# Layer-0 FFN: later start of the quartered products, ada-column loads and steps redistributed, weight splits held back around the lead product

A Trainium2 kernel in Tile, reviewed for correctness before it was run.

## The reference

~~~python
import jax, jax.numpy as jnp
from jax import lax
import numpy as np
D_MODEL = 1024
BATCH = 1
SEQ = 512
DEPTH = 2
GRID_W = 64
CTX_LEN = 256
EPS = 1e-6
FOURIER_HEADS = 4
FOURIER_HEAD_DIM = D_MODEL // 8
FOURIER_WIDTH = FOURIER_HEADS * FOURIER_HEAD_DIM
HEAD_DIM = 64
N_Q_HEADS = (D_MODEL // 2) // HEAD_DIM
N_KV_HEADS = 2
GQA_GROUP = N_Q_HEADS // N_KV_HEADS
ATTN_WIDTH = N_Q_HEADS * HEAD_DIM
KV_WIDTH = N_KV_HEADS * HEAD_DIM
Q_END = FOURIER_WIDTH + ATTN_WIDTH
IN_WIDTH = Q_END + 2 * KV_WIDTH
MIX_WIDTH = FOURIER_WIDTH + ATTN_WIDTH
WINDOW = 128
BLOCK = 128
ROPE_THETA = 10000.0
POOL_WINDOWS = (2, 4, 8, 16)
POOL_GROUP = D_MODEL // len(POOL_WINDOWS)
FFN_HIDDEN = ((-(-8 * D_MODEL // 3)) + 255) // 256 * 256
N_EVEN = (DEPTH + 1) // 2
N_ODD = DEPTH // 2
kernel_name = "hybrid_fourier_window_pool_dit"
def rms_norm(x, g):
    xf = x.astype(jnp.float32)
    y = xf * lax.rsqrt(jnp.mean(xf * xf, axis=-1, keepdims=True) + EPS)
    return (y * g.astype(jnp.float32)).astype(x.dtype)
def ada_mod(cond, w, b):
    m = jax.nn.silu(cond) @ w + b
    return jnp.split(m[..., None, :], 6, axis=-1)
def modulate(h, shift, scale):
    return h * (1 + scale) + shift
def axial_rope_tables(n_tokens):
    rows = n_tokens // GRID_W
    row = jnp.repeat(jnp.arange(rows, dtype=jnp.float32), GRID_W)
    col = jnp.tile(jnp.arange(GRID_W, dtype=jnp.float32), rows)
    n_freq = HEAD_DIM // 4
    inv = ROPE_THETA ** (-jnp.arange(n_freq, dtype=jnp.float32) / n_freq)
    ang = jnp.concatenate([row[:, None] * inv[None], col[:, None] * inv[None]], axis=-1)
    return jnp.cos(ang), jnp.sin(ang)
def apply_rope(x, cos, sin):
    xf = x.astype(jnp.float32).reshape(*x.shape[:-1], HEAD_DIM // 2, 2)
    x1, x2 = xf[..., 0], xf[..., 1]
    c, s = cos[:, None, :], sin[:, None, :]
    out = jnp.stack([x1 * c - x2 * s, x1 * s + x2 * c], axis=-1).reshape(x.shape)
    return out.astype(x.dtype)
def fourier_mix(u):
    B, N, _ = u.shape
    uh = u.astype(jnp.float32).reshape(B, N, FOURIER_HEADS, FOURIER_HEAD_DIM)
    y = jnp.fft.fftn(uh, axes=(1, 3), norm='ortho').real
    return y.reshape(B, N, FOURIER_WIDTH).astype(u.dtype)
def sink_logits(sink, lead_shape):
    s = sink.astype(jnp.float32).reshape(1, N_KV_HEADS, GQA_GROUP, 1, 1)
    return jnp.broadcast_to(s, lead_shape + (1,))
def window_attention(q, k, v, k_ctx, v_ctx, sink):
    B, S = q.shape[:2]
    L = k_ctx.shape[1]
    nb = S // BLOCK
    scale = HEAD_DIM ** -0.5
    pad = ((0, 0), (BLOCK, BLOCK), (0, 0), (0, 0))
    kp, vp = jnp.pad(k, pad), jnp.pad(v, pad)
    qb = q.reshape(B, nb, BLOCK, N_KV_HEADS, GQA_GROUP, HEAD_DIM).transpose(1, 0, 2, 3, 4, 5)
    def one_block(args):
        i, q_i = args
        start = i * BLOCK
        k_i = lax.dynamic_slice_in_dim(kp, start, 3 * BLOCK, axis=1)
        v_i = lax.dynamic_slice_in_dim(vp, start, 3 * BLOCK, axis=1)
        qpos = start + jnp.arange(BLOCK)
        kpos = start - BLOCK + jnp.arange(3 * BLOCK)
        valid = (jnp.abs(kpos[None, :] - qpos[:, None]) <= WINDOW) & (kpos[None, :] >= 0) & (kpos[None, :] < S)
        s_win = jnp.einsum('bqkgd,bjkd->bkgqj', q_i, k_i).astype(jnp.float32) * scale
        s_win = jnp.where(valid[None, None, None], s_win, -jnp.inf)
        s_ctx = jnp.einsum('bqkgd,bckd->bkgqc', q_i, k_ctx).astype(jnp.float32) * scale
        logits = jnp.concatenate([s_win, s_ctx, sink_logits(sink, s_win.shape[:-1])], axis=-1)
        p = jax.nn.softmax(logits, axis=-1)
        p_win = p[..., :3 * BLOCK].astype(v.dtype)
        p_ctx = p[..., 3 * BLOCK:3 * BLOCK + L].astype(v.dtype)
        return (jnp.einsum('bkgqj,bjkd->bqkgd', p_win, v_i)
                + jnp.einsum('bkgqc,bckd->bqkgd', p_ctx, v_ctx))
    o = lax.map(one_block, (jnp.arange(nb), qb))
    return o.transpose(1, 0, 2, 3, 4, 5).reshape(B, S, ATTN_WIDTH)
def context_attention(q_c, k_c, v_c, sink):
    B, L = q_c.shape[:2]
    qg = q_c.reshape(B, L, N_KV_HEADS, GQA_GROUP, HEAD_DIM)
    s = jnp.einsum('bqkgd,bckd->bkgqc', qg, k_c).astype(jnp.float32) * HEAD_DIM ** -0.5
    p = jax.nn.softmax(jnp.concatenate([s, sink_logits(sink, s.shape[:-1])], axis=-1), axis=-1)
    p = p[..., :L].astype(v_c.dtype)
    return jnp.einsum('bkgqc,bckd->bqkgd', p, v_c).reshape(B, L, ATTN_WIDTH)
def even_mixer(xn, xcn, w_in, w_out, sink, cos, sin, with_ctx_out):
    B, S, _ = xn.shape
    L = xcn.shape[1]
    proj = xn @ w_in
    f_in = proj[..., :FOURIER_WIDTH]
    q = proj[..., FOURIER_WIDTH:Q_END].reshape(B, S, N_Q_HEADS, HEAD_DIM)
    k = proj[..., Q_END:Q_END + KV_WIDTH].reshape(B, S, N_KV_HEADS, HEAD_DIM)
    v = proj[..., Q_END + KV_WIDTH:].reshape(B, S, N_KV_HEADS, HEAD_DIM)
    q = apply_rope(q, cos, sin)
    k = apply_rope(k, cos, sin)
    kv_c = xcn @ w_in[:, Q_END:]
    k_c = kv_c[..., :KV_WIDTH].reshape(B, L, N_KV_HEADS, HEAD_DIM)
    v_c = kv_c[..., KV_WIDTH:].reshape(B, L, N_KV_HEADS, HEAD_DIM)
    attn = window_attention(q, k, v, k_c, v_c, sink)
    y = jnp.concatenate([fourier_mix(f_in), attn], axis=-1) @ w_out
    if not with_ctx_out:
        return y, None
    fq_c = xcn @ w_in[:, :Q_END]
    f_c = fq_c[..., :FOURIER_WIDTH]
    q_c = fq_c[..., FOURIER_WIDTH:].reshape(B, L, N_Q_HEADS, HEAD_DIM)
    attn_c = context_attention(q_c, k_c, v_c, sink)
    y_c = jnp.concatenate([fourier_mix(f_c), attn_c], axis=-1) @ w_out
    return y, y_c
def pool_mix(h, w_pool, scale):
    B, N, _ = h.shape
    hf = h.astype(jnp.float32)
    csum = jnp.pad(jnp.cumsum(hf, axis=1), ((0, 0), (1, 0), (0, 0)))
    t = np.arange(N)
    outs = []
    for g, w in enumerate(POOL_WINDOWS):
        lo = np.clip(t - w // 2, 0, N)
        hi = np.clip(t + w // 2, 0, N)
        sl = slice(g * POOL_GROUP, (g + 1) * POOL_GROUP)
        cg = csum[..., sl]
        count = jnp.asarray(hi - lo, dtype=jnp.float32)[None, :, None]
        outs.append((cg[:, hi] - cg[:, lo]) / count - hf[..., sl])
    y = jnp.stack(outs, axis=2).astype(h.dtype)
    y = jnp.einsum('bngc,gcd->bngd', y, w_pool).reshape(B, N, D_MODEL)
    return y * scale
def swiglu(h, w1, w3, w2):
    return (jax.nn.silu(h @ w1) * (h @ w3)) @ w2
def setup_inputs(seed: int = 0) -> dict:
    key = jax.random.key(seed)
    ks = jax.random.split(key, 18)
    f32 = jnp.float32
    def nrm(k, shape, s=1.0):
        return s * jax.random.normal(k, shape, f32)
    return {
        'x': nrm(ks[0], (BATCH, SEQ, D_MODEL)),
        'c': nrm(ks[1], (BATCH, D_MODEL)),
        'ctx': nrm(ks[2], (BATCH, CTX_LEN, D_MODEL)),
        'c_ctx': nrm(ks[3], (D_MODEL,)),
        'ada_w': nrm(ks[4], (DEPTH, D_MODEL, 6 * D_MODEL), 0.5 * D_MODEL ** -0.5),
        'ada_b': nrm(ks[5], (DEPTH, 6 * D_MODEL), 0.02),
        'norm_mix_g': 1.0 + nrm(ks[6], (DEPTH, D_MODEL), 0.05),
        'norm_ffn_g': 1.0 + nrm(ks[7], (DEPTH, D_MODEL), 0.05),
        'mix_in_w': nrm(ks[8], (N_EVEN, D_MODEL, IN_WIDTH), D_MODEL ** -0.5),
        'mix_out_w': nrm(ks[9], (N_EVEN, MIX_WIDTH, D_MODEL), MIX_WIDTH ** -0.5),
        'attn_sink': nrm(ks[10], (N_EVEN, N_Q_HEADS), 0.5),
        'pool_w': nrm(ks[11], (N_ODD, len(POOL_WINDOWS), POOL_GROUP, POOL_GROUP), POOL_GROUP ** -0.5),
        'pool_scale': 1.0 + nrm(ks[12], (N_ODD, D_MODEL), 0.1),
        'ffn_w1': nrm(ks[13], (DEPTH, D_MODEL, FFN_HIDDEN), D_MODEL ** -0.5),
        'ffn_w3': nrm(ks[14], (DEPTH, D_MODEL, FFN_HIDDEN), D_MODEL ** -0.5),
        'ffn_w2': nrm(ks[15], (DEPTH, FFN_HIDDEN, D_MODEL), FFN_HIDDEN ** -0.5),
        'final_g': 1.0 + nrm(ks[16], (D_MODEL,), 0.05),
    }
def reference(x, c, ctx, c_ctx, ada_w, ada_b, norm_mix_g, norm_ffn_g, mix_in_w, mix_out_w,
              attn_sink, pool_w, pool_scale, ffn_w1, ffn_w3, ffn_w2, final_g):
    n_tokens = x.shape[1]
    cos, sin = axial_rope_tables(n_tokens)
    last_ctx_reader = max(range(0, DEPTH, 2))
    h, hc = x, ctx
    for layer in range(DEPTH):
        sh1, sc1, g1, sh2, sc2, g2 = ada_mod(c, ada_w[layer], ada_b[layer])
        update_ctx = layer < last_ctx_reader
        need_ctx_in = update_ctx or (layer % 2 == 0 and layer <= last_ctx_reader)
        if need_ctx_in:
            csh1, csc1, cg1, csh2, csc2, cg2 = ada_mod(c_ctx, ada_w[layer], ada_b[layer])
            xcn = modulate(rms_norm(hc, norm_mix_g[layer]), csh1, csc1)
        xn = modulate(rms_norm(h, norm_mix_g[layer]), sh1, sc1)
        j = layer // 2
        if layer % 2 == 0:
            y, y_c = even_mixer(xn, xcn, mix_in_w[j], mix_out_w[j], attn_sink[j], cos, sin, update_ctx)
        else:
            y = pool_mix(xn, pool_w[j], pool_scale[j])
            y_c = pool_mix(xcn, pool_w[j], pool_scale[j]) if update_ctx else None
        h = h + g1 * y
        hn = modulate(rms_norm(h, norm_ffn_g[layer]), sh2, sc2)
        h = h + g2 * swiglu(hn, ffn_w1[layer], ffn_w3[layer], ffn_w2[layer])
        if update_ctx:
            hc = hc + cg1 * y_c
            hcn = modulate(rms_norm(hc, norm_ffn_g[layer]), csh2, csc2)
            hc = hc + cg2 * swiglu(hcn, ffn_w1[layer], ffn_w3[layer], ffn_w2[layer])
    return rms_norm(h, final_g)
_drawn_inputs = setup_inputs
def setup_inputs(seed=0):
    import zlib
    import numpy as np
    out = dict(_drawn_inputs(seed))
    spreads = {}
    factors = {'ctx': 3.798, 'norm_mix_g': 3.625, 'norm_ffn_g': 2.669, 'attn_sink': 8.0}
    for name, (base, spread) in spreads.items():
        noise = np.random.default_rng([zlib.crc32(name.encode()), seed]).standard_normal(out[name].shape)
        drawn = base * np.exp(spread * noise) if base else spread * noise
        out[name] = __import__('jax').numpy.asarray(drawn.astype(out[name].dtype))
    for name, factor in factors.items():
        out[name] = (out[name] * factor).astype(out[name].dtype)
    return out
~~~

## The kernel before

This version passed the check below.

Parts that the change does not touch are left out, as marked.

~~~python
from contextlib import ExitStack
import concourse.bass as bass
import concourse.tile as tile
from concourse import mybir
from concourse.masks import make_identity
from concourse._compat import with_exitstack
F32 = mybir.dt.float32
F32R = mybir.dt.float32r
BF16 = mybir.dt.bfloat16
AF = mybir.ActivationFunctionType
ALU = mybir.AluOpType
AX = mybir.AxisListType
PSUM = bass.MemoryType.PSUM
P = 128
T = 512
L = 256
KT = 8
D = 1024
NHID = 22
GROUPS = [(0, 8), (8, 8), (16, 6)]
QUARTERED = (frozenset(range(6, NHID)), frozenset(range(4, NHID)))
COLUMNS = ((2, 3, 4, 5, 9, 11, 13, 17, 19), (1, 2, 3, 4, 5, 6, 7))
NA = 16
EPS = 1e-6
WINS = (2, 4, 8, 16)
NEG = -1e38
@with_exitstack
def kernel_body(
    ctx: ExitStack,
    tc: tile.TileContext,
    xT: bass.AP,
    cond: bass.AP,
    condR: bass.AP,
    ctxT: bass.AP,
# ... lines 35 to 51 left out
):
    nc = tc.nc
    cp = ctx.enter_context(tc.tile_pool(name="cp", bufs=1))
    wp_ = ctx.enter_context(tc.tile_pool(name="wp", bufs=3))
    pb = ctx.enter_context(tc.tile_pool(name="pb", bufs=2))
    mm = ctx.enter_context(tc.tile_pool(name="mm", bufs=3, space=PSUM))
    fl = ctx.enter_context(tc.tile_pool(name="fl", bufs=1, space=PSUM))
    wide = ExitStack()
    ss = wide.enter_context(tc.tile_pool(name="ss", bufs=2, space=PSUM))
    def act(out, in_, func=AF.Copy, **kw):
        return nc.scalar.activation(out=out, in_=in_, func=func, **kw)
    DVE, ACT, PE, SP = [getattr(mybir.EngineType, e) for e in ("DVE", "Activation", "PE", "SP")]
    def last(engine):
        return next(q for q in reversed(nc.cur_bb.bb.instructions) if q.engine == engine)
    def pinned(engine, f, *a):
        with tc.issue_after(last(engine)):
            f(*a)
    def f32(ap):
        return ap.bitcast(F32)
    def big(name):
        return pb.tile([P, 4, T], F32R, tag="b8", bufs=4, name=name)
    cond_sb = cp.tile([P, KT, 2], F32, name="cond_sb")
    nc.sync.dma_start(out=cond_sb, in_=cond)
    h = cp.tile([P, KT, T], F32, name="h")
    for i, j in ((0, 2), (2, 4), (4, 6), (6, 8)):
        nc.sync.dma_start(out=h[:, i:j, :], in_=xT[:, i:j, :])
    adaB_sb = cp.tile([P, 2, 48], F32, name="adaB_sb")
    g_sb = cp.tile([P, 6, KT], F32, name="g_sb")
    sink_sb = cp.tile([P, 8], F32, name="sink_sb")
    ones = cp.tile([P, P], F32, name="ones")
    nc.vector.memset(ones, 1.0)
    eps = cp.tile([P, 1], F32, name="eps")
    nc.vector.memset(eps, EPS)
    ident = cp.tile([P, P], F32, name="ident")
    make_identity(nc, ident)
    identb = cp.tile([P, P], BF16, name="identb")
    nc.vector.tensor_copy(identb, ident)
    mask_f = wp_.tile([P, 2, P], F32, tag="whi", bufs=3, name="mask_f")
    nc.vector.memset(mask_f, 0.0)
    nc.gpsimd.affine_select(out=mask_f[:, 0, :], in_=mask_f[:, 0, :], pattern=[[1, P]],
                            compare_op=ALU.is_ge, fill=NEG, base=0, channel_multiplier=-1)
    nc.gpsimd.affine_select(out=mask_f[:, 1, :], in_=mask_f[:, 1, :], pattern=[[-1, P]],
                            compare_op=ALU.is_ge, fill=NEG, base=0, channel_multiplier=1)
    mask = cp.tile([P, 2, P], BF16, name="mask")
    nc.vector.tensor_copy(mask, mask_f)
    nsink = cp.tile([P, 8], F32, name="nsink")
    condB = cp.tile([P, D], F32, name="condB")
    def raw_tile(n, name):
        return wp_.tile([P, n], F32, tag="raw", bufs=4, name=name)
    alt = {"pool": None}
    class Stream:
        def __init__(self, units, LD=4, LS=2):
            self.units, self.LD, self.LS, self.raw, self.ready, self.used = units, LD, LS, [], [], 0
            self.whole, self.slots = {i for i, u in enumerate(units) if len(u) > 2}, 0
        def load(self, n):
            while len(self.raw) < min(n, len(self.units)):
                src, m = self.units[len(self.raw)][:2]
                self.raw.append(raw_tile(m, "w_r"))
                nc.sync.dma_start(out=self.raw[-1], in_=src)
        def fill(self, used):
            while len(self.ready) < min(used + self.LS, len(self.units)):
                k = len(self.ready)
                if k in self.whole:
                    break
                self.load(k + 1)
                self.ready.append(self.split(self.raw[k]))
            self.load(used + self.LD)
        def split(self, src):
            n = src.shape[-1]
            hi, lo = self.slots_for(n)
            act(hi, src)
            nc.vector.tensor_tensor(lo, src, f32(hi), op=ALU.subtract)
            return hi, lo
        def take(self, n):
            k = len(self.ready)
            self.load(k + n)
            self.ready += [None] * n
            return self.raw[k:k + n]
        def skip(self, n):
            self.used += n
            self.load(self.used + self.LD)
        def get(self):
            self.used += 1
            self.fill(self.used)
            return self.ready[self.used - 1]
        def peek(self, n):
            self.load(self.used + n + 1)
            return self.raw[self.used + n]
        def slots_for(self, n):
            pool, t = (wp_, "") if alt["pool"] is None or self.slots % 2 == 0 else (alt["pool"], "2")
            self.slots += 1
            return [pool.tile([P, n], F32R, tag=w + t, bufs=3, name=m) for w, m in (("whi", "w_h"), ("wlo", "w_l"))]
    def passes(acc, w, m, start, stop, shared=False):
        (wh, wl), (mh, ml) = w, m
        nc.tensor.matmul(acc, wh, mh, start=start, stop=False, skip_group_check=shared)
        nc.tensor.matmul(acc, wl, mh, start=False, stop=False, skip_group_check=shared)
        nc.tensor.matmul(acc, wh, ml, start=False, stop=stop, skip_group_check=shared)
    def ada_load(src, alloc):
        units = []
        for u in range(4):
            units.append(alloc())
            nc.sync.dma_start(out=units[-1], in_=src[:, 2 * u:2 * u + 2, :].rearrange("p k c -> p (k c)"))
        return units
    def ada_cols(rows, ps2, nt, ncond):
        for t in range(nt):
            nc.tensor.transpose(ps2[:, t * P:(t + 1) * P], rows[:, t * P:(t + 1) * P], ident)
        red = cp.tile([P, nt, ncond], F32, tag=f"adared{nt}", bufs=2, name="red")
# ... lines 159 to 161 left out
    ada = [cp.tile([P, 48], F32, name=f"ada{l}") for l in range(2)]
    class AdaCols:
        def __init__(self, blocks):
            self.tasks = [(l, t) for l, t0 in blocks for t in range(t0, t0 + 8)]
            self.raw, self.done, self.ahead, self.room = [], 0, 1, [lambda: raw_tile(1024, "ada_r")]
        def load(self, n):
            while len(self.raw) < min(n, len(self.tasks)):
                l, t = self.tasks[len(self.raw)]
                self.raw.append(self.room[len(self.raw) % len(self.room)]())
                nc.sync.dma_start(out=self.raw[-1], in_=adaR[48 * l + t])
        def step(self):
            if self.done == len(self.tasks):
                return
            self.load(self.done + 1)
# ... lines 176 to 179 left out
            if t % 8 == 7:
                c = slice(t - 7, t + 1)
                nc.vector.tensor_tensor(ada[l][:, c], ada[l][:, c], adaB_sb[:, l, c], op=ALU.add)
            self.load(self.done + self.ahead)
    class Norm:
        def __init__(self, pool, n, warm_at=1, sq=("tmp", 8, "tmp", 8), eng=None, direct=1, pool_at=()):
            self.pool_at = pool_at
            self.pool, self.n, self.warm_at, self.sq, self.eng = pool, n, warm_at, sq, eng
            self.nacc, self.parts = KT - direct, []
        def add(self, kt, src):
            sq, n = self.sq, self.n
            tag, bufs = sq[:2] if kt else sq[2:]
            s = self.pool.tile([P, n], F32, tag=tag, bufs=bufs, name="sq")
            if kt in self.pool_at:
                nc.gpsimd.tensor_tensor(s, src, src, op=ALU.mult)
            else:
                act(s, src, AF.Square)
            if kt == self.warm_at:
                warm = cp.tile([P, 1], F32, tag="warm", bufs=2, name="warm")
                act(warm, s[:, 0:1], AF.Sqrt)
            if kt == 0 or kt >= self.nacc:
                self.parts.append(s)
            else:
                (self.eng or nc.vector).tensor_tensor(self.parts[0], self.parts[0], s, op=ALU.add)
        def rstd_cols(self, ps=None):
            if ps is None:
                ps = mm.tile([P, 512], F32, tag="mm", name="nrm_ps")
            nb = self.n // P
            for m, src_ in enumerate(self.parts):
                for b in range(nb):
                    nc.tensor.matmul(ps[:, b:b + 1], src_[:, b * P:(b + 1) * P], ones[:, 0:1],
                                     start=(m == 0 and b == 0), stop=(m == len(self.parts) - 1 and b == nb - 1))
            std = cp.tile([P, nb], F32, tag="stdc", bufs=2, name="std")
            act(std, ps[:, 0:nb], AF.Sqrt, scale=1.0 / D, bias=eps)
            rs = cp.tile([P, nb], F32, tag="stdc", bufs=2, name="rs")
            nc.vector.reciprocal(out=rs, in_=std)
            return rs
        def rstd_short(self):
            rs = self.rstd_cols()
            bc = mm.tile([P, 512], F32, tag="mm", name="bc_ps")
            for b in range(self.n // P):
                nc.tensor.matmul(bc[:, b * P:(b + 1) * P], rs[:, b:b + 1].broadcast_to([P, P]), ident, start=True,
                                 stop=True)
            return bc
        def rstd(self, evac=False, banks=None):
            n, nb = self.n, self.n // P
            R = 32 * nb
            ps = banks[0] if banks else mm.tile([P, 512], F32, tag="mm", name="nrm_ps")
# ... lines 228 to 232 left out
            std = cp.tile([P, P], F32, tag="std", bufs=2, name="std")
            act(std[:R], ps[:R, 0:P], AF.Sqrt, scale=1.0 / D, bias=eps[:R])
            rs = cp.tile([P, P], F32, tag="std", bufs=2, name="rs")
            nc.vector.reciprocal(out=rs[:R], in_=std[:R])
            bc = banks[1] if banks else mm.tile([P, 512], F32, tag="mm", name="bc_ps")
# ... lines 238 to 242 left out
            rstd = self.pool.tile([P, n], F32, tag="Uh" if n == T else "gr", bufs=1, name="rstd")
            act(rstd, bc[:, :n])
            return rstd
    class Lead:
# ... lines 247 to 261 left out
        def product(self):
# ... lines 263 to 265 left out
            self.hp = ss.tile([P, 1024], F32, tag="s", name="h_ps")
# ... lines 267 to 271 left out
            ps = mm.tile([P, 512], F32, tag="mm", name="sh_ps")
            for m in range(2):
                nc.tensor.matmul(ps[:, m:m + 1], self.wb[m], ones[:, 0:1], start=True, stop=True)
            b = cp.tile([P, 2], F32, tag="lb", bufs=1, name="lb")
# ... lines 276 to 292 left out
    def norm_apply(pool, src, n, rstd, A, B, hi, lo, late=None, u=None):
        if u is None:
            u = pool.tile([P, n], F32, tag="tmp", bufs=8, name="nrm_u")
# ... lines 296 to 304 left out
    def scale_cols(l, t0, gi, name):
        a = cp.tile([P, KT], F32, name=name)
# ... lines 307 to 321 left out
    with ExitStack() as es:
        pa = es.enter_context(tc.tile_pool(name="pa", bufs=1))
        pt = es.enter_context(tc.tile_pool(name="pt", bufs=2))
        def sl(name, n=512, dt=F32, tag="tmp", bufs=8):
            return pt.tile([P, n], dt, tag=tag, bufs=bufs, name=name)
# ... lines 327 to 329 left out
        warm = cp.tile([P, 1], F32, tag="warm", bufs=2, name="warm")
        act(warm, condS[:, 0, 0:1], AF.Sqrt, scale=0.0)
        nx = Norm(pt, T, warm_at=None, direct=3, pool_at=(1, 4))
        for k in range(KT):
            nx.add(k, h[:, k, :])
        xn = []
        s1 = ss.tile([P, 1024], F32, tag="s", name="s_kv")
        s2 = ss.tile([P, 1024], F32, tag="s", name="s_cx")
        rstd_x = nx.rstd(evac=True)
        ctx_sb = [sl("ctx_sb", tag="ft", bufs=4) for _ in range(4)]
        ctx_v = [ctx_sb[k // 2][:, (k % 2) * L:(k % 2 + 1) * L] for k in range(KT)]
        XH, XL = [[big(n) for _ in range(2)] for n in ("XH", "XL")]
        perm_sb = pa.tile([P, P], F32, name="perm_sb")
# ... lines 343 to 345 left out
        def unit():
            nu[0] += 1
            return raw_tile(512, "ada_q") if nu[0] % 3 == 0 else sl("ada_q", tag="q", bufs=8)
        adau = []
        def ada_rows(units, ps, n):
            for u, r in enumerate(units):
                for k in range(2):
                    kt = 2 * u + k
# ... lines 354 to 361 left out
        def mod_cols(kt, rows):
            red = ada_cols(rows, misc[:, 256:512], 2, 2)
            m = cp.tile([P, 2, 2], F32, name=f"mcol{kt}")
            b = adaB_sb[:, 0, kt:kt + 9:8]
            nc.vector.tensor_tensor(m, red, b.unsqueeze(2).broadcast_to([P, 2, 2]), op=ALU.add)
            a = cp.tile([P, 2], F32, name=f"acol{kt}")
# ... lines 368 to 380 left out
        def split_w(kt):
            raw = war[kt]
            wh = wp_.tile([P, 512], F32R, tag="whi", bufs=3, name="wa_h")
            act(wh, raw[:, 0:512])
            wl = wp_.tile([P, 512], F32R, tag="wlo", bufs=3, name="wa_l")
# ... lines 386 to 397 left out
        def project_x(kt, tiles):
            wh, wl, kh, kl = wsp[kt]
            for j in tiles:
                if j < 2:
                    w = (kh[:, j * P:(j + 1) * P], kl[:, j * P:(j + 1) * P])
                else:
                    w = (wh[:, (j - 2) * P:(j - 1) * P], wl[:, (j - 2) * P:(j - 1) * P])
                passes(accs[j], w, xn[kt], kt == 0, kt == KT - 1)
# ... lines 406 to 412 left out
        def project_ctx(kt):
            for j in range(2):
                c0 = (kt % 2) * 256 + j * P
                w = [t[:, c0:c0 + P] for t in wkv[kt // 2]]
                passes(s2[:, j * L:(j + 1) * L], w, cn[kt], kt == 0 and j == 0, kt == KT - 1 and j == 1)
        dh, dl = [], []
        def dft_constants():
            for c0, n in ((0, 772), (772, 774)):
                dr = raw_tile(n, "dft_r")
                nc.sync.dma_start(out=dr, in_=dft[:, c0:c0 + n])
                a = sl("dh", n=774, dt=F32R, tag="d3", bufs=8)
                act(a[:, :n], dr)
                b = sl("dl", n=774, dt=F32R, tag="d3", bufs=8)
                nc.vector.tensor_tensor(b[:, :n], dr, f32(a[:, :n]), op=ALU.subtract)
                dh.append(a)
                dl.append(b)
        acol = AdaCols([(0, 8 * k) for k in range(2, 6)])
        for kt in range(3):
            load_kt(kt)
        r0 = last(ACT)
        with tc.issue_after(nx.summed):
            rows = mod_rows(0)
        mod_cols(0, rows)
        a0 = last(DVE)
        prep_x(0)
        with tc.issue_after(a0), tc.issue_after(r0):
            split_w(0)
        split_w(1)
        accs = [s1[:, 0:512], s1[:, 512:1024]]
        accs += [mm.tile([P, 512], F32, tag="mm", name=f"q_ps{j}") for j in range(3)]
        accs.append(fl.tile([P, 512], F32, tag="fl", name="q_ps3"))
        rows = mod_rows(1)
        for kt in range(KT):
# ... lines 446 to 469 left out
            if kt == 6:
                Ct = sl("Ct", tag="Uh", bufs=1)
                nc.sync.dma_start(out=Ct, in_=rope[:, P:P + 512])
                rstd_c = ncx.rstd(evac=True, banks=(misc[:, 0:128], misc[:, 256:512]))
                for k in range(3):
                    prep_ctx(k)
                dft_constants()
                ws.fill(0)
        KH = [sl(f"KH{i}", n=774, dt=F32R, tag="d3", bufs=8) for i in range(2)]
        KL = [sl(f"KL{i}", n=774, dt=F32R, tag="d3", bufs=8) for i in range(2)]
        QS = [sl(f"QS{i}", dt=F32R, tag="q", bufs=8) for i in range(8)]
        VS = pa.tile([P, 6, 2, 64], F32, name="VS")
# ... lines 482 to 485 left out
        def swap(r0, sw):
            nc.tensor.matmul(sw, perm_sb, r0, start=True, stop=True)
            t1 = sl("r_t1")
            nc.gpsimd.tensor_tensor(t1, r0, Ct, op=ALU.mult)
# ... lines 490 to 515 left out
        k0 = take(s1[:, 0:512], s1[:, 0:512])
        q3 = take(qps[3], None)
        vt = [sl("vt"), sl("vt", n=L)]
        for k in range(2):
# ... lines 520 to 536 left out
        CD, SD = dcon(0, 0, P), dcon(0, P, P)
        CE = [dcon(0, 256 + 258 * i, 258) for i in range(2)]
        SO = [dcon(1, 258 * i, 258) for i in range(2)]
        RW = dcon(1, 516, 258, rows=2)
        us = []
        def fourier_in(i):
            w = ws.get()
            fp = fl.tile([P, 512], F32, tag="fl", name="f_ps")
# ... lines 545 to 551 left out
        def fourier_dft(i):
            f = us[i]
            U = sl("U", n=514, tag="ft", bufs=4)
# ... lines 555 to 563 left out
            gp = fl.tile([P, 512], F32, tag="fl", name="g_ps")
# ... lines 565 to 572 left out
            ep = fl.tile([P, 512], F32, tag="fl", name="e_ps")
# ... lines 574 to 585 left out
            op = fl.tile([P, 512], F32, tag="fl", name="o_ps")
# ... lines 587 to 597 left out
        def scores(i, jp, s_, st):
# ... lines 599 to 604 left out
            sp = ss.tile([P, 1024], F32, tag="s", name="s_ps")
# ... lines 606 to 609 left out
            for mi, (b, which) in enumerate(masks):
                c = lo_ + (b - b0) * P
                nc.tensor.matmul(sp[:, c:c + P], identb, mask[:, which, :], start=False,
                                 stop=(mi == len(masks) - 1))
            mx = sl("mx", n=1, tag="mx", bufs=4)
            nc.vector.tensor_reduce(out=mx, in_=sp[:, lo_:hi_], op=ALU.max, axis=AX.X)
            nc.vector.tensor_scalar(nm[:, c1:c1 + 1], mx, -0.125, nsink[:, 4 * kv + j:4 * kv + j + 1],
                                    op0=ALU.mult, op1=ALU.min)
            p = sl("p", n=640, tag="p", bufs=10)
            act(p[:, :hi_ - lo_], sp[:, lo_:hi_], AF.Exp, scale=0.125, bias=nm[:, c1:c1 + 1],
# ... lines 620 to 632 left out
        def attn_out(i, jp, st):
            kbs = blocks(i) + [4, 5]
            N = len(kbs)
            nm, sm, Ps = st
            def turn(n):
                tp = mm.tile([P, 512], F32, tag="mm", name="t_ps")
# ... lines 639 to 643 left out
            ops = mm.tile([P, 512], F32, tag="mm", name="pv_ps")
            th = turn(0)
            r4 = recip(jp, nm, sm)
            for n in range(N):
                nxt = turn(n + 1) if n + 1 < N else None
                for kv in range(2):
                    nc.tensor.matmul(ops[64 * kv:64 * kv + 64, 0:256], VS[:, kbs[n], kv, :],
# ... lines 651 to 655 left out
            for j in range(2):
                for kv in range(2):
                    c = 2 * kv + j
                    nc.tensor.matmul(rp[64 * kv:64 * kv + 64, j * P:(j + 1) * P],
                                     r4[:, c:c + 1].broadcast_to([P, 64]), ident, start=True, stop=True,
                                     tile_position=(0, 64 * kv))
            rb = sl("rb")[:, 0:256]
# ... lines 663 to 670 left out
        def mix_part(dt, half, mh, ml):
            w = ws.get()
            acc = (fl if half == 0 else mm).tile([P, 512], F32, tag="fl" if half == 0 else "mm", name="mo_ps")
            for k in range(4):
# ... lines 675 to 690 left out
        def run(gen, n):
            for _ in range(n):
                next(gen, None)
        def stats():
            return sl("nm", n=4, tag="nm", bufs=4), sl("sm", n=4, tag="sm", bufs=4), [None] * 4
        run(f_in, 4)
        kc = s2[:, 0:256]
# ... lines 698 to 703 left out
        vp = ss.tile([P, 1024], F32, tag="s", name="v_ps")
        values(0, vt[0], vp[:, 0:512])
        values(4, vt[1], vp[:, 512:768])
        run(f_in, 4)
        units = [(i, jp) for i in range(4) for jp in range(2)]
        st = stats()
        for s_ in range(4):
            scores(0, 0, s_, st)
            if s_ == 0:
                q2 = swap(*q2)
                split_q(1, rot(*q1))
            if s_ == 1:
                q3 = swap(q3[0], mm.tile([P, 512], F32, tag="mm", name="sw_ps"))
            if s_ > 1:
                split_q(s_, rot(*(q2, q3)[s_ - 2]))
            run(f_in, 3)
        ADA, DFT, MIX = (3, 5, 5, 5, 4, 4, 3, 3), (0, 5, 5, 6, 0, 0, 0, 0), (0, 0, 0, 0, 9, 9, 8, 6)
        def fill(u, n, N):
            def due(c):
                return c[u] * (n + 1) // N - c[u] * n // N
            if u == 0:
                run(f_in, 2)
            run(f_dft, due(DFT))
            run(f_mix, due(MIX))
            for _ in range(due(ADA)):
                pinned(DVE, acol.step)
        for u, (i, jp) in enumerate(units):
            out = attn_out(i, jp, st)
            if u < 7:
                st = stats()
            for n in range(len(blocks(i)) + 2):
                if u < 7 and n < 4:
                    scores(*units[u + 1], n, st)
                next(out)
                fill(u, n, len(blocks(i)) + 2)
            if u == 0:
                run(f_in, 32)
                YH, YL, OH, OL = [big(n) for n in ("YH", "YL", "OH", "OL")]
            for _ in out:
                pass
        run(f_mix, 32)
        while acol.done < len(acol.tasks):
            acol.step()
        nrm = Norm(pt, T, eng=nc.gpsimd, direct=2)
        Af = scale_cols(0, 32, 2, "Af0")
        lead = Lead(0, Af, lambda kt, m: sl("hA", n=(512, 640)[m], dt=F32R, tag="qp"[m], bufs=(8, 10)[m])[:, 0:512],
                    sl("wb", tag="g", bufs=2))
        for dt in range(KT):
            for _ in mix_part(dt, 1, OH, OL):
                pass
            nrm.add(dt, h[:, dt, :])
            lead.add(dt)
        rstd = nrm.rstd()
        lead.product()
    pf = ctx.enter_context(tc.tile_pool(name="pf", bufs=2))
    stage = ExitStack()
    pq = bh = bl = None
    alt["pool"] = pf
    def sf(name, n=512, dt=F32, tag="tmp", bufs=6):
        return pf.tile([P, n], dt, tag=tag, bufs=bufs, name=name)
    def ada_home():
        return pf.tile([P, 1024], F32, tag="adar", bufs=2, name="ada_r")
    acol1 = AdaCols([(1, 8 * k) for k in range(6)])
    acol1.room, acol1.ahead = [ada_home], 2
    class Quarters:
        def __init__(self, pool, l, hn, us):
            self.pool, self.hn, self.us = pool, hn, us
            self.B = ada[l][:, 24:32]
            self.dB = cp.tile([P, 4], F32, name="dB")
            nc.vector.tensor_tensor(self.dB, self.B[:, 4:8], self.B[:, 0:4], op=ALU.subtract)
            self.t, self.f, self.ahead, self.work = {}, {}, [], []
        def pieces(self):
            for n in (3, 1, 2, 4):
                f = self.f[n] = self.pool.tile([P, 4, 256], F32, tag="s", bufs=2, name="t_f")
                for k in range(4):
                    ua, ub, o = self.us[k], self.us[k + 4], f[:, k, :]
                    if n == 1:
                        nc.vector.tensor_tensor(o, ua[:, 256:512], ua[:, 0:256], op=ALU.subtract)
                    else:
                        src = ub[:, 0:256] if n == 4 else ub[:, 256:512]
                        other = ua[:, 256:512] if n == 3 else self.f[n // 2][:, k, :]
                        sc = self.dB[:, k:k + 1] if n == 3 else self.B[:, 4 + k:5 + k]
                        nc.vector.scalar_tensor_tensor(out=o, in0=src, scalar=sc, in1=other, op0=ALU.add,
                                                       op1=ALU.subtract)
                hi = self.pool.tile([P, 4, 256], F32R, tag="t", bufs=8, name="t_h")
                act(hi, f)
                lo = self.pool.tile([P, 4, 256], F32R, tag="t", bufs=8, name="t_l")
# ... lines 791 to 798 left out
        def prepare(self):
            d1, d3 = [u[0] for u in ws.units[len(ws.ready):len(ws.ready) + 2]]
            r1, r3 = ws.take(2)
            n = dict(a1=self.low(*ws.slots_for(1024), r1, d1))
            self.ahead.append(n)
            yield
            s12 = self.pool.tile([P, 1024], F32, tag="s", bufs=2, name="s_f")
            nc.vector.tensor_tensor(s12[:, 0:512], r3[:, 0:512], r3[:, 512:1024], op=ALU.add)
            nc.vector.tensor_tensor(s12[:, 512:1024], s12[:, 0:512], r1[:, 0:512], op=ALU.subtract)
            n["s12"] = ws.split(s12)
            yield
            s34 = self.pool.tile([P, 1024], F32, tag="s", bufs=2, name="s_f")
            nc.vector.tensor_tensor(s34[:, 0:512], r1[:, 0:512], r3[:, 0:512], op=ALU.subtract)
            nc.vector.tensor_tensor(s34[:, 512:1024], r1[:, 512:1024], s12[:, 512:1024], op=ALU.subtract)
            hi, lo = [self.pool.tile([P, 512], F32R, tag="a22" + t, bufs=2, name="w_" + t) for t in "hl"]
            n["a22"] = self.low(hi, lo, r3[:, 512:1024], d3[:, 512:1024])
            n["s34"] = ws.split(s34)
            yield
        def step(self, i):
            if i == 0:
                self.work.append(self.prepare())
# ... lines 820 to 822 left out
        def moving(self, n, k):
            if n[0] == "t":
                return [x[:, k, :] for x in self.t[int(n[1])]]
            kt, c = k + (4 if n[1] == "2" else 0), slice(0, 256) if n[2] == "1" else slice(256, 512)
            return [x[:, c] for x in self.hn[kt]]
        def product(self, acc, w, c0, m, start=False):
            for k in range(4):
                s_ = slice(c0 + k * P, c0 + k * P + P)
                passes(acc, [x[:, s_] for x in w], self.moving(m, k), start and k == 0, k == 3, True)
        def run(self, left):
            w = self.ahead.pop(0)
            ws.skip(2)
            r = [self.ps.tile([P, 256], F32, tag=f"q{q}", bufs=1, name="h_ps") for q in range(4)]
            x, y, si, c = sf("x"), sf("y"), sf("si"), sf("c_q")
            q0, q1 = slice(0, 256), slice(256, 512)
            self.product(r[0], w["a1"], 0, "b11", start=True)
            act(x[:, q0], r[0])
            if left > 0:
                self.step(1)
            else:
                ws.fill(ws.used)
            self.product(r[2], w["s12"], 0, "t1", start=True)
            self.product(r[1], w["s12"], 512, "t2", start=True)
            nc.vector.tensor_tensor(x[:, q1], x[:, q0], r[1], op=ALU.add)
            nc.vector.tensor_tensor(y[:, q0], x[:, q1], r[2], op=ALU.add)
            self.product(r[0], w["a1"], 512, "b21")
            act(si[:, q0], r[0], AF.Silu)
            self.product(r[3], w["s34"], 0, "t3", start=True)
            nc.vector.tensor_tensor(c[:, q1], y[:, q0], r[3], op=ALU.add)
            if left > 0:
                self.step(2)
            if left > 1:
                self.step(0)
            self.product(r[2], w["s34"], 512, "b22")
            nc.vector.tensor_tensor(y[:, q1], x[:, q1], r[2], op=ALU.add)
# ... lines 858 to 863 left out
    def ffn(l, rstd, A, lead, each=None, then=None):
        nonlocal ss
        phase = ExitStack()
        pool = phase.enter_context(tc.tile_pool(name="pt8", bufs=1, reuse_waits="tile"))
        nrm = Norm(pf, T, sq=("tmp", 6, "tmp", 6))
        hn, late, us = [], [], []
        quartered = sorted(QUARTERED[l])
        for kt in range(KT):
            if kt % 4 == 0:
                HH, HL = big("hnh"), big("hnl")
            hh, hl = HH[:, kt % 4, :], HL[:, kt % 4, :]
            us.append(sf("nrm_u", tag="a", bufs=NA) if quartered else None)
            late.append(norm_apply(pf, h[:, kt, :], T, rstd, A[:, kt:kt + 1], ada[l][:, 24 + kt:25 + kt], hh, hl,
                                   late[-1] if late else (lambda: None), us[-1]))
            hn.append((hh, hl))
        late[-1]()
        if quartered:
            quarters = Quarters(pool, l, hn, us)
            pieces = quarters.pieces()
        order, narrow = ExitStack(), ExitStack()
        if quartered:
            order.enter_context(tc.manual_schedule(engines={PE, SP}))
        for gi, (j0, nj) in enumerate(GROUPS):
            a = []
            for j in range(j0, j0 + nj):
                if j == 0:
                    av = lead.result(rstd, sf)
                elif j in quartered:
                    if j == quartered[0]:
                        wide.close()
                        quarters.ps = narrow.enter_context(tc.tile_pool(name="sq", bufs=1, space=PSUM,
                                                                        reuse_waits="tile"))
                    av = quarters.run(j0 + nj - 1 - j)
                else:
                    wA, wB = ws.get(), ws.get()
                    hp = ss.tile([P, 1024], F32, tag="s", name="h_ps")
                    for kt in range(KT):
                        s_ = slice(kt * P, (kt + 1) * P)
                        for m, w in enumerate((wA, wB)):
                            passes(hp[:, m * 512:(m + 1) * 512], (w[0][:, s_], w[1][:, s_]), hn[kt], kt == 0,
                                   kt == KT - 1)
                    si = sf("si")
                    act(si, hp[:, 0:512], AF.Silu)
                    av = sf("av")
                    nc.vector.tensor_tensor(av, si, hp[:, 512:1024], op=ALU.mult)
                ah, al = sf("ah", dt=F32R, tag="a", bufs=NA), sf("al", dt=F32R, tag="a", bufs=NA)
                act(ah, av)
                nc.vector.tensor_tensor(al, av, f32(ah), op=ALU.subtract)
                a.append((ah, al))
                if quartered and j < quartered[0]:
                    for _ in range((0, 1, 2, 1, 0, 0)[j]):
                        next(pieces)
                    if j + 1 == quartered[0]:
                        for i in (0, 1, 2, 0):
                            quarters.step(i)
                if j in COLUMNS[l]:
                    pinned(DVE, acol1.step)
            if gi == len(GROUPS) - 1:
                phase.close()
                if then:
                    then()
            for dt in range(KT):
                wh, wl = ws.get()
                if j0 + nj in quartered and dt >= KT - 3:
                    for i in ((0,), (1,), (2, 0))[dt - KT + 3]:
                        quarters.step(i)
                acc = mm.tile([P, 512], F32, tag="mm", name="w2_ps")
                for j in range(nj):
                    s_ = slice(j * P, (j + 1) * P)
                    passes(acc, (wh[:, s_], wl[:, s_]), a[j], j == 0, j == nj - 1)
                nc.vector.scalar_tensor_tensor(out=h[:, dt, :], in0=acc, scalar=ada[l][:, 40 + dt:41 + dt],
                                               in1=h[:, dt, :], op0=ALU.mult, op1=ALU.add)
                if l == 0:
                    early = gi < 2 and dt < KT - 3
                    acol1.room = [ada_home] + early * [lambda: pool.tile([P, 1024], F32, tag="s", bufs=2, name="ada_r")]
                    acol1.ahead = 2 + early
                    for _ in range(2 if early else gi < 2 or dt < 6):
                        pinned(DVE, acol1.step)
                if gi == len(GROUPS) - 1:
                    nrm.add(dt, h[:, dt, :])
                    if each:
                        each(dt)
        order.close()
        if quartered:
            narrow.close()
            ss = wide.enter_context(tc.tile_pool(name="ss", bufs=2, space=PSUM, reuse_waits="tile"))
        return nrm
    xs, A1, PX = [], [], []
    def pool_stage():
        nonlocal pq, bh, bl
        pq = stage.enter_context(tc.tile_pool(name="pq", bufs=1, reuse_waits="tile"))
        bh = pq.tile([P, 4, 536], F32R, tag="bh", bufs=1, name="bh")
        bl = pq.tile([P, 4, 40], F32R, tag="bl", bufs=1, name="bl")
# ... lines 957 to 963 left out
    def pool_shift(u):
        raw = ws.peek(2)
        w = sf("wsh")
        for q in range(2):
            s_ = w[:, q * 256:q * 256 + 256]
            for k in range(2):
                kt = 4 * u + 2 * q + k
                b, r = ada[1][:, kt:kt + 1], raw[:, q * 512 + k * 256:q * 512 + k * 256 + 256]
                if k == 0:
                    nc.vector.tensor_scalar_mul(s_, r, b)
                else:
                    nc.vector.scalar_tensor_tensor(out=s_, in0=r, scalar=b, in1=s_, op0=ALU.mult, op1=ALU.add)
        shift.append(w)
# ... lines 977 to 989 left out
    G1 = cp.tile([P, KT], F32, name="G1")
# ... lines 991 to 993 left out
    def pool_z(g):
        if g % 2 == 0:
            pw.append(ws.get())
        wph, wpl = pw[-1]
        zp = ss.tile([P, 1024], F32, tag="s", name="z_ps")
        zs = []
        for half in range(2):
# ... lines 1001 to 1007 left out
            zh, zl = [pq.tile([P, 512], F32R, tag="z", bufs=10, name=n) for n in ("zh", "zl")]
# ... lines 1009 to 1018 left out
    def pool_band(g, zs):
        for t in range(2):
            dt = 2 * g + t
            acc = mm.tile([P, 512], F32, tag="mm", name="pl_ps")
            for b, t0, t1, o0, e0, eo in spans:
                zh, zl = [z_[:, (b % 2) * 256 + t * P:(b % 2) * 256 + t * P + P] for z_ in zs[b // 2]]
                bm = bh[:, g, o0:o0 + t1 - t0]
                nc.tensor.matmul(acc[:, t0:t1], zh, bm, start=(b == 0), stop=False)
                if b in (0, 3):
                    nc.tensor.matmul(acc[:, e0:e0 + 8], zh, bl[:, g, eo:eo + 8], start=False, stop=False)
                nc.tensor.matmul(acc[:, t0:t1], zl, bm, start=False, stop=(b == 2))
            nc.vector.scalar_tensor_tensor(out=h[:, dt, :], in0=acc, scalar=G1[:, dt:dt + 1],
                                           in1=h[:, dt, :], op0=ALU.mult, op1=ALU.add)
            nrm.add(dt, h[:, dt, :])
            lead.add(dt)
    Af1 = scale_cols(1, 32, 3, "Af1")
    lead = Lead(1, Af1, lambda kt, m: sf("hA", dt=F32R, tag="a", bufs=NA), sf("wb", n=2 * P, tag="wb", bufs=1))
    for u in range(2):
        ps = mm.tile([P, 512], F32, tag="mm", name="wsh_ps")
        nc.tensor.matmul(ps, ones, shift[u], start=True, stop=True)
        shift[u] = pq.tile([P, 512], F32, tag="shift", bufs=2, name="shift")
        act(shift[u], ps)
    zg = pool_z(0)
    for g in range(4):
        zn = pool_z(g + 1) if g < 3 else None
        pool_band(g, zg)
        zg = zn
# ... lines 1046 to 1122 left out
def kernel(**inputs):
# ... lines 1124 to 1131 left out
    for name, a in host.items():
        arrays[f"in_{name}_dram"] = a
        args.append(nc.dram_tensor(f"in_{name}_dram", a.shape, _mybir.dt.from_np(a.dtype), kind="ExternalInput").ap())
    args.append(nc.dram_tensor("out_0_dram", (KT, P, T), _mybir.dt.from_np(_np.dtype("float32")),
# ... lines 1136 to 1142 left out
~~~

## The change

The change computes hidden tiles 6 to 9 of the layer-0 FFN with the plain product and starts the quartered product at tile 10. It moves the last layer-0 ada block out of the attention phase and finishes every layer-1 ada column inside the layer-0 FFN, through one helper, `columns`, that borrows the idle "s" buffers of the FFN pool for extra prefetch. Splits of the next weights are held back during the lead product and resumed in the norm loop. The `pf` pool now waits per tile when it takes over old memory.

~~~diff
--- before.py
+++ after.py
@@ -17,10 +17,10 @@
 KT = 8
 D = 1024
 NHID = 22
 GROUPS = [(0, 8), (8, 8), (16, 6)]
-QUARTERED = (frozenset(range(6, NHID)), frozenset(range(4, NHID)))
-COLUMNS = ((2, 3, 4, 5, 9, 11, 13, 17, 19), (1, 2, 3, 4, 5, 6, 7))
+QUARTERED = (frozenset(range(10, NHID)), frozenset(range(4, NHID)))
+COLUMNS = {2: 1, 3: 2, 4: 4, 5: 4, 6: 4, 7: 4, 8: 4, 9: 2}
 NA = 16
 EPS = 1e-6
 WINS = (2, 4, 8, 16)
 NEG = -1e38
@@ -101,16 +101,16 @@
     alt = {"pool": None}
     class Stream:
         def __init__(self, units, LD=4, LS=2):
             self.units, self.LD, self.LS, self.raw, self.ready, self.used = units, LD, LS, [], [], 0
-            self.whole, self.slots = {i for i, u in enumerate(units) if len(u) > 2}, 0
+            self.whole, self.slots, self.hold = {i for i, u in enumerate(units) if len(u) > 2}, 0, False
         def load(self, n):
             while len(self.raw) < min(n, len(self.units)):
                 src, m = self.units[len(self.raw)][:2]
                 self.raw.append(raw_tile(m, "w_r"))
                 nc.sync.dma_start(out=self.raw[-1], in_=src)
         def fill(self, used):
-            while len(self.ready) < min(used + self.LS, len(self.units)):
+            while not self.hold and len(self.ready) < min(used + self.LS, len(self.units)):
                 k = len(self.ready)
                 if k in self.whole:
                     break
                 self.load(k + 1)
@@ -425,9 +425,9 @@
                 b = sl("dl", n=774, dt=F32R, tag="d3", bufs=8)
                 nc.vector.tensor_tensor(b[:, :n], dr, f32(a[:, :n]), op=ALU.subtract)
                 dh.append(a)
                 dl.append(b)
-        acol = AdaCols([(0, 8 * k) for k in range(2, 6)])
+        acol = AdaCols([(0, 8 * k) for k in range(2, 5)])
         for kt in range(3):
             load_kt(kt)
         r0 = last(ACT)
         with tc.issue_after(nx.summed):
@@ -716,9 +716,9 @@
                 q3 = swap(q3[0], mm.tile([P, 512], F32, tag="mm", name="sw_ps"))
             if s_ > 1:
                 split_q(s_, rot(*(q2, q3)[s_ - 2]))
             run(f_in, 3)
-        ADA, DFT, MIX = (3, 5, 5, 5, 4, 4, 3, 3), (0, 5, 5, 6, 0, 0, 0, 0), (0, 0, 0, 0, 9, 9, 8, 6)
+        ADA, DFT, MIX = (2, 2, 2, 2, 4, 4, 4, 4), (0, 5, 5, 6, 0, 0, 0, 0), (0, 0, 0, 0, 9, 9, 8, 6)
         def fill(u, n, N):
             def due(c):
                 return c[u] * (n + 1) // N - c[u] * n // N
             if u == 0:
@@ -753,19 +753,25 @@
                 pass
             nrm.add(dt, h[:, dt, :])
             lead.add(dt)
         rstd = nrm.rstd()
+        ws.hold = True
         lead.product()
-    pf = ctx.enter_context(tc.tile_pool(name="pf", bufs=2))
+        ws.hold = False
+    pf = ctx.enter_context(tc.tile_pool(name="pf", bufs=2, reuse_waits="tile"))
     stage = ExitStack()
     pq = bh = bl = None
     alt["pool"] = pf
     def sf(name, n=512, dt=F32, tag="tmp", bufs=6):
         return pf.tile([P, n], dt, tag=tag, bufs=bufs, name=name)
     def ada_home():
         return pf.tile([P, 1024], F32, tag="adar", bufs=2, name="ada_r")
-    acol1 = AdaCols([(1, 8 * k) for k in range(6)])
-    acol1.room, acol1.ahead = [ada_home], 2
+    acol1 = AdaCols([(0, 40)] + [(1, 8 * k) for k in range(6)])
+    def columns(n, more):
+        acol1.room = [ada_home] + [lambda: more.tile([P, 1024], F32, tag="s", bufs=2, name="ada_r")] * (more is not None)
+        acol1.ahead = 2 * len(acol1.room) - (more is not None)
+        for _ in range(n):
+            pinned(DVE, acol1.step)
     class Quarters:
         def __init__(self, pool, l, hn, us):
             self.pool, self.hn, self.us = pool, hn, us
             self.B = ada[l][:, 24:32]
@@ -874,8 +880,10 @@
             hh, hl = HH[:, kt % 4, :], HL[:, kt % 4, :]
             us.append(sf("nrm_u", tag="a", bufs=NA) if quartered else None)
             late.append(norm_apply(pf, h[:, kt, :], T, rstd, A[:, kt:kt + 1], ada[l][:, 24 + kt:25 + kt], hh, hl,
                                    late[-1] if late else (lambda: None), us[-1]))
+            if kt == 2:
+                ws.fill(ws.used)
             hn.append((hh, hl))
         late[-1]()
         if quartered:
             quarters = Quarters(pool, l, hn, us)
@@ -910,15 +918,15 @@
                 act(ah, av)
                 nc.vector.tensor_tensor(al, av, f32(ah), op=ALU.subtract)
                 a.append((ah, al))
                 if quartered and j < quartered[0]:
-                    for _ in range((0, 1, 2, 1, 0, 0)[j]):
+                    for _ in range((0, 1, 2, 1)[j] if j < 4 else 0):
                         next(pieces)
                     if j + 1 == quartered[0]:
                         for i in (0, 1, 2, 0):
                             quarters.step(i)
-                if j in COLUMNS[l]:
-                    pinned(DVE, acol1.step)
+                if l == 0 and j in COLUMNS:
+                    columns(COLUMNS[j], pool if 3 < j < 9 else None)
             if gi == len(GROUPS) - 1:
                 phase.close()
                 if then:
                     then()
@@ -933,13 +941,9 @@
                     passes(acc, (wh[:, s_], wl[:, s_]), a[j], j == 0, j == nj - 1)
                 nc.vector.scalar_tensor_tensor(out=h[:, dt, :], in0=acc, scalar=ada[l][:, 40 + dt:41 + dt],
                                                in1=h[:, dt, :], op0=ALU.mult, op1=ALU.add)
                 if l == 0:
-                    early = gi < 2 and dt < KT - 3
-                    acol1.room = [ada_home] + early * [lambda: pool.tile([P, 1024], F32, tag="s", bufs=2, name="ada_r")]
-                    acol1.ahead = 2 + early
-                    for _ in range(2 if early else gi < 2 or dt < 6):
-                        pinned(DVE, acol1.step)
+                    columns((2 - dt // 6, 2 - (dt > 2), dt < 6)[gi], pool if gi < 2 and dt < KT - 3 else None)
                 if gi == len(GROUPS) - 1:
                     nrm.add(dt, h[:, dt, :])
                     if each:
                         each(dt)
~~~

## The check

The check is the build for the chip, then a run in the instruction-level simulator with its race detector on. The run must end, and the outputs must be finite and agree with the reference within bounds. The ways it can end:

A. it passes
B. a data race: two accesses to the same memory (SBUF, PSUM or DRAM) that nothing orders, a PSUM bank conflict among them
C. a semaphore race: a wait that different increments can meet, or an increment or clear that is not ordered with a wait and can change what the wait sees
D. deadlock or hang: instructions wait on each other for ever, whether the build finds the cycle, the simulator stops, or the run times out
E. NaN or inf turns up in an output or on the way
F. wrong values: finite, but they differ from the reference by more than the check allows
G. a read of memory that was never written or still holds another tile's data, or an access out of bounds
H. the build refuses the kernel: no space, an operand or instruction that the hardware rules do not allow, or a check of the builder such as low-precision accumulation
I. the chip stops the program with an error

## The review, before the run

**Ada counts.** `acol` now has 24 tasks, and `ADA` sums to 24. Units 0–3 give 2+2+2+2 = 8 steps, so gate block 16 with its bias add is complete before `MIX` starts at unit 4. `acol1` has 56 tasks. The steps are 19 (j=2..7), 14 (group 0), 6 (j=8, 9), 11 (group 1) and 6 (group 2), which is 56 exactly. Block (0,40) ends at j=5, before the first w2 accumulation reads `ada[l][:, 40+dt]`. The layer-1 blocks are written before the code shown reads them. Safe.

**`ws.hold`.** The last `mix_part` leaves two split units ready. If `lead.product()` takes the usual two, neither `get` runs past `ready`. Meanwhile `load(used + LD)` leaves four unsplit raws in four "raw" slots. Nothing else needs that tag until `ws.fill(ws.used)` at `kt == 2` splits two. In layer 1 that call should do nothing. Safe.

**Stream position.** At j=9 `fill` breaks on the first whole unit, so `len(ws.ready)` is the first unit of tile 10, as `prepare` expects. Group 0 now skips the late `quarters.step` calls because 8 is not in `quartered`. Safe.

**PSUM and tag "a".** `ss` serves j=8 and 9 and closes at j=10 before `sq` opens. `pieces` still ends at j=3, so the eight `nrm_u` tiles are free for j=4. Safe.

**`reuse_waits="tile"` on `pf`.** Other pools already use it in the same way. Low risk.

**Tag "s" of `pt8`, two slots.** This is the place to trust least. It serves `t_f`, `s12`, `s34`, the ada prefetch up to dt=4 in groups 0 and 1, and now also the ada prefetch at j=4..8. With two rooms, odd indices go to "s" and `ahead` is 3.

- After group 0, dt=7: done 33, loaded 35. Raws 33 and 34 are in "adar".
- j=8, `columns(4, pool)`, allocates 35(s), 36, 37(s), 38, 39(s) while consuming 33–36.
- At the end of j=8: done 37, loaded 40. Raws 37, 38 and 39 are outstanding, and 37 and 39 hold both "s" slots.

At j=9 the code runs `for i in (0, 1, 2, 0): quarters.step(i)` before `columns(2, None)`. Step 1 first-writes `s12` and step 2 first-writes `s34`. `s34` reads `s12[:, 512:1024]` after its own first write, so both slots are needed at once.

Passing `None` at j=9 only stops new loads into "s"; it does not empty the slots. The two steps at j=9 consume raws 37 and 38. Both are pinned behind the last DVE instruction, which may itself depend on `s34`.

Even if raw 37 goes early and `s12` takes its slot, raw 39 remains. Its step is in group 1, dt=0, and `pinned(DVE, acol1.step)` places it after that dt's `scalar_tensor_tensor` into `h`. That instruction needs `acc` over `a[0..7]`, tiles 8–15. Tile 10 needs `self.product(r[3], w["s34"], ...)`, which needs `s34`, which needs the slot of raw 39. The cycle closes, and reordering ready work cannot break it.

The old code prefetched into "s" only up to dt=4 and consumed one column at dt=5 and one at dt=6, before `s34` at dt=7. With 14 and 30 columns done after dt=4, index parity left no "s" raw outstanding when `s34` came. The new schedule has no such gap at j=8/9.

In group 1, 47 columns are done after dt=4, so raw 49 is still in "s" when `s34` is written at dt=7. There the dt=7 accumulation does not need `s34`, so that case only delays.

**Other classes.** Tile generates the semaphores, so races are unlikely. No tag or size grew, so space is unchanged. The arithmetic is of the same kind as before. The slot cycle shows when the kernel is built, before any value is computed.

A 3%, B 1%, C 0.5%, D 92%, E 0.5%, F 1%, G 1%, H 1%, I 0%.

Forecast: D.

## The result

The version deadlocked.

~~~text
DeadlockException: Deadlock detected!
Tile s_f_3779 (needed by I-3780, InstTensorTensor from kernel.py::812) is waiting for a slot of tag 's' of pool 'pt8' (bufs=2); all of that tag's slots are held by ada_r_3705, ada_r_3711.
Tile w_r_3811 (needed by I-3812, InstDMACopy from kernel.py::110) is waiting for a slot of tag 'raw' of pool 'wp' (bufs=4); all of that tag's slots are held by w_r_3634, w_r_3640, w_r_3713, w_r_3715.
If the tiles on a line above must be live at the same time, raise bufs= for their tag or give some of them another tag.
  line 1141, in kernel: with _tile.TileContext(nc) as tc:
~~~

## The repair

A later version passed the same check. Against the failing version:

~~~diff
--- before.py
+++ after.py
@@ -919,36 +919,36 @@
                 nc.vector.tensor_tensor(al, av, f32(ah), op=ALU.subtract)
                 a.append((ah, al))
                 if quartered and j < quartered[0]:
                     for _ in range((0, 1, 2, 1)[j] if j < 4 else 0):
                         next(pieces)
                     if j + 1 == quartered[0]:
                         for i in (0, 1, 2, 0):
                             quarters.step(i)
                 if l == 0 and j in COLUMNS:
-                    columns(COLUMNS[j], pool if 3 < j < 9 else None)
+                    columns(COLUMNS[j], pool if 3 < j < 8 else None)
             if gi == len(GROUPS) - 1:
                 phase.close()
                 if then:
                     then()
             for dt in range(KT):
                 wh, wl = ws.get()
                 if j0 + nj in quartered and dt >= KT - 3:
                     for i in ((0,), (1,), (2, 0))[dt - KT + 3]:
                         quarters.step(i)
                 acc = mm.tile([P, 512], F32, tag="mm", name="w2_ps")
                 for j in range(nj):
                     s_ = slice(j * P, (j + 1) * P)
                     passes(acc, (wh[:, s_], wl[:, s_]), a[j], j == 0, j == nj - 1)
                 nc.vector.scalar_tensor_tensor(out=h[:, dt, :], in0=acc, scalar=ada[l][:, 40 + dt:41 + dt],
                                                in1=h[:, dt, :], op0=ALU.mult, op1=ALU.add)
                 if l == 0:
-                    columns((2 - dt // 6, 2 - (dt > 2), dt < 6)[gi], pool if gi < 2 and dt < KT - 3 else None)
+                    columns((2 - dt // 6, 2 - (dt > 2), dt < 6)[gi], pool if gi == 0 else None)
                 if gi == len(GROUPS) - 1:
                     nrm.add(dt, h[:, dt, :])
                     if each:
                         each(dt)
         order.close()
         if quartered:
             narrow.close()
             ss = wide.enter_context(tc.tile_pool(name="ss", bufs=2, space=PSUM, reuse_waits="tile"))
         return nrm
~~~

## Which parts matter

Each of these was run through the same check:

- only the part of the repair at lines 928 to 928 (from `columns(COLUMNS[j], pool if 3 < j < 9 else None)`) of the failing version: passed the check
- only the part of the repair at lines 945 to 945 (from `columns((2 - dt // 6, 2 - (dt > 2), dt < 6)[gi], pool if gi < 2 and dt`) of the failing version: deadlocked, as before

## Why

**Where the waiter and the holders stand.** Line 812 of the failing version is line 806 of the earlier one, because the hunk `@@ -753,19 +753,25 @@` adds six lines above it. Line 806 is the first write of `s12` in `prepare`. The waiter is therefore an `s12`, and the holders are two ada prefetch tiles.

At the start of j=8, 33 columns are done and 35 are loaded. `columns(COLUMNS[j], pool if 3 < j < 9 else None)` runs four steps with two rooms and `ahead` 3. It loads indices 35 to 39, and the odd ones go to tag "s". It consumes 33 to 36. Indices 37 and 39 then hold both "s" slots.

The tile numbers fit this, if each `tile()` call and each instruction takes one number:

- 3705 and 3711 are six apart. That is two steps of one consuming instruction, one tile and one load.
- 3711 and 3712 are index 39 and its load. 3713 to 3716 are the two loads of j=9's `ws.get()` calls.
- 3717 is `hp`, and 3718 to 3765 are 8 × 2 × 3 = 48 matmuls.
- 3766 to 3773 run from `si` to the subtraction into `al`. 3774 to 3778 are the two `a1` tiles and three numbers for `low`, whose body is left out.
- 3779 is then `s12`.

In code order, the prefetches at j=8 come first. `s12` at j=9, in `for i in (0, 1, 2, 0)`, comes next. The steps that read index 37 (also at j=9, after the quarter steps) and index 39 (group 1, dt=0) come last.

**The ring.** `s12` waits for a slot. Index 37 gives its slot back after its step, which is pinned by `tc.issue_after(last(engine))` behind the latest DVE instruction in code.

That instruction is the subtraction in `ws.split(s34)`, or one in the following `low`. The split needs `s34`, which reads `s12`. The following `a1` tiles share a tag with the split tiles of `s12`, since `slots_for` alternates, so they are first written after them. Either way the step waits for `s12`.

Index 39 is later still. Its step is pinned behind the accumulation at dt=0, which needs tiles 8 to 15 and so the quartered products.

The "raw" line of the message reads as a consequence. 3713 and 3715 are counted above. 3634 and 3640 are six apart, which fits j=8's loads with a four-number split between them. With the default `LD=4`, these four are the raw pairs of tiles 10 and 11. Tile 10's pair is read by `s12` and `s34`. `w_r_3811` is a later load and is not counted out here.

**The repair.** The runs of parts decide. The change to `3 < j < 8` alone passes, and the change at line 945 alone deadlocks as before. With no pool at j=8, `ahead` is 2 and every new load goes to "adar". The outstanding indices 37 and 38 then hold no "s" slot, and `s12` and `s34` get both. This removes the dependency, so it is a cure.

Line 945 is not needed for the check. It opens the second room for all of group 0, where no quarter step runs, and closes it for group 1. In group 1 the unrepaired line leaves indices 47 and 49 in "s" after dt=4. Index 47 is consumed at dt=5. Index 49 is pinned behind the dt=7 accumulation, which does not need that `s34`. That is at most a delay, and the run with line 928 alone passed with it.

**Not settled.** The bodies of `low`, `step` and the middle of `AdaCols.step` are left out. The runs do not show which DVE instruction the pin names.

## On a chip

Nothing reaches a chip: the build raises `DeadlockException` inside the TileContext, so no program comes out of it. If the same order were synchronised by hand, the waits could never all be met, and the Trainium skill's page "Debugging Trainium Hangs" lists an unsatisfiable set of waits as a cause of kernel hangs; that form was not run.

## The review in hindsight

The forecast was right. The step that decided it was the count "At the end of j=8: done 37, loaded 40. Raws 37, 38 and 39 are outstanding, and 37 and 39 hold both "s" slots", set against the quarter steps that come before `columns(2, None)` at j=9. The remark that passing `None` stops loads but does not empty slots is the heart of the fault. The judgement that group 1 "only delays" is borne out by the run that repaired only j=8.

One real looseness remains. The review left the nearest ring open with "which may itself depend on `s34`", and then closed the argument through raw 39 and the second slot. The message shows `s12` itself waiting with both slots held, so raw 37 had not been given back.

This could have been argued from printed code, short of the bodies of `low` and `step`. `ws.split(s34)` issues a DVE subtraction after `s12`. If the following `low` issues a later DVE instruction, its `a1` tiles share a tag with the split tiles of `s12` and must be first written after them.

## What to carry to other kernels

When a prefetcher borrows slots of a tag that another consumer needs, count which indices still hold those slots at the consumer's first write. Switching the borrowing off for new loads does not return slots already taken.
Then look at what releases each borrowed tile: if the reader of every slot's holder comes later in code and is pinned behind an instruction that needs the waiting tile, the ring is closed and reordering cannot open it. Redo the count whenever the number of steps, the parity of the rooms or the start of the consumer moves.
